# A change to a kernel

A Trainium2 kernel in Tile. Each change is traced through the code before it is run; then its result is given, and at the end why.

## The inputs

From the reference program:

~~~python
D_MODEL = 1024
BATCH = 1
SEQ = 512
DEPTH = 1
A_HEADS = 8
A_KV_HEADS = 2
A_HEAD_DIM = 64
WINDOW = 128
BLOCK = 128
B_HEADS = 8
B_NOPE_DIM = 64
B_ROPE_DIM = 32
B_V_DIM = 64
B_Q_RANK = 768
B_KV_RANK = 256
ROPE_THETA = 10000.0
N_GROUPS = 4
EXPERTS_PER_GROUP = 8
N_EXPERTS = N_GROUPS * EXPERTS_PER_GROUP
EXPERT_FF = 256
TOP_K_IN_GROUP = 2
LN_EPS = 1e-5
RMS_EPS = 1e-6
DEEPNORM_ALPHA = (2 * DEPTH) ** 0.25
DEEPNORM_BETA = (8 * DEPTH) ** -0.25
A_Q_COLS = A_HEADS * A_HEAD_DIM
A_KV_COLS = A_KV_HEADS * A_HEAD_DIM
A_WIDTH = A_HEADS * A_HEAD_DIM
B_WIDTH = B_HEADS * B_V_DIM
MIX_WIDTH = A_WIDTH + B_WIDTH
IN_SPLITS = (A_Q_COLS,
             A_Q_COLS + A_KV_COLS,
             A_Q_COLS + 2 * A_KV_COLS,
             A_Q_COLS + 2 * A_KV_COLS + B_Q_RANK,
             A_Q_COLS + 2 * A_KV_COLS + B_Q_RANK + B_KV_RANK)
IN_COLS = A_Q_COLS + 2 * A_KV_COLS + B_Q_RANK + B_KV_RANK + B_ROPE_DIM
NEG_BIG = -1e30
_drawn_inputs = setup_inputs
def setup_inputs(seed: int = 0) -> dict:
    key = jax.random.key(seed)
    ks = jax.random.split(key, 26)
    L, D = DEPTH, D_MODEL
    f32 = jnp.float32
    def nrm(k, shape, scale):
        return jax.random.normal(k, shape, f32) * scale
    offs = jax.random.randint(ks[1], (BATCH, 1), 0, 4096, dtype=jnp.int32)
    positions = jnp.arange(SEQ, dtype=jnp.int32)[None, :] + offs
    return {
        "x": nrm(ks[0], (BATCH, SEQ, D), 1.0),
        "positions": positions,
        "ln_emb_g": 1.0 + nrm(ks[2], (D,), 0.02),
        "ln_emb_b": nrm(ks[3], (D,), 0.02),
        "w_in": nrm(ks[4], (L, D, IN_COLS), D ** -0.5),
        "a_sink": nrm(ks[5], (L, A_HEADS), 1.0),
        "q_a_norm_g": 1.0 + nrm(ks[6], (L, B_Q_RANK), 0.02),
        "w_q_b": nrm(ks[7], (L, B_Q_RANK, B_HEADS * (B_NOPE_DIM + B_ROPE_DIM)), B_Q_RANK ** -0.5),
        "kv_a_norm_g": 1.0 + nrm(ks[8], (L, B_KV_RANK), 0.02),
        "w_kv_b": nrm(ks[9], (L, B_KV_RANK, B_HEADS * (B_NOPE_DIM + B_V_DIM)), B_KV_RANK ** -0.5),
        "out_norm_a_g": 1.0 + nrm(ks[10], (L, A_WIDTH), 0.02),
        "out_norm_b_g": 1.0 + nrm(ks[11], (L, B_WIDTH), 0.02),
        "w_out": nrm(ks[12], (L, MIX_WIDTH, D), MIX_WIDTH ** -0.5 * DEEPNORM_BETA),
        "ln_attn_g": 1.0 + nrm(ks[13], (L, D), 0.02),
        "ln_attn_b": nrm(ks[14], (L, D), 0.02),
        "w_group": nrm(ks[15], (L, D, N_GROUPS), D ** -0.5),
        "b_group": nrm(ks[16], (L, N_GROUPS), 0.01),
        "w_expert": nrm(ks[17], (L, D, N_EXPERTS), D ** -0.5),
        "b_expert": nrm(ks[18], (L, N_EXPERTS), 0.01),
        "w_gate": nrm(ks[19], (L, N_EXPERTS, D, EXPERT_FF), D ** -0.5),
        "w_up": nrm(ks[20], (L, N_EXPERTS, D, EXPERT_FF), D ** -0.5),
        "w_down": nrm(ks[21], (L, N_EXPERTS, EXPERT_FF, D), EXPERT_FF ** -0.5 * DEEPNORM_BETA),
        "ln_ffn_g": 1.0 + nrm(ks[22], (L, D), 0.02),
        "ln_ffn_b": nrm(ks[23], (L, D), 0.02),
    }
def setup_inputs(seed=0):
    import zlib
    import numpy as np
    out = dict(_drawn_inputs(seed))
    spreads = {}
    factors = {'a_sink': 8.0,
     'q_a_norm_g': 5.322,
     'kv_a_norm_g': 4.053,
     'out_norm_a_g': 42.89,
     'out_norm_b_g': 45.474,
     'b_group': 27.894,
     'b_expert': 8.0,
     'ln_ffn_g': 22.529,
     'ln_ffn_b': 23.212}
    for name, (base, spread) in spreads.items():
        noise = np.random.default_rng([zlib.crc32(name.encode()), seed]).standard_normal(out[name].shape)
        drawn = base * np.exp(spread * noise) if base else spread * noise
        out[name] = __import__('jax').numpy.asarray(drawn.astype(out[name].dtype))
    for name, factor in factors.items():
        out[name] = (out[name] * factor).astype(out[name].dtype)
    return out
~~~

## The kernel

This version passes the check below. Parts that the changes do not touch are left out, as marked.

~~~python
from collections import deque
from contextlib import ExitStack
import numpy as np
import concourse.bass as bass
import concourse.bacc as bacc
import concourse.tile as tile
from concourse.bass import ds
from concourse import mybir
from concourse.bass_utils import run_bass_kernel_spmd
F32 = mybir.dt.float32
F32R = mybir.dt.float32r
BF16 = mybir.dt.bfloat16
# ... lines 13 to 17 left out
P = 128
S = 512
D = 1024
NT = S // P
NK = D // P
H = 8
NE = 32
FF = 256
CAP = 64
# ... lines 27 to 59 left out
def build(tc, A, out):
    nc = tc.nc
    V, SC, PO, PE, SY = nc.vector, nc.scalar, nc.gpsimd, nc.tensor, nc.sync
    top = ExitStack()
    def pool(stack, name, bufs=1, side="left", space=None):
# ... lines 65 to 76 left out
    with top:
# ... lines 78 to 85 left out
        m1 = pool(top, "m1")
# ... lines 87 to 102 left out
        def load_x(t):
            x_ = lp.tile([P, D], F32, name="xt", bufs=3)
            for i in range(2):
                SY.dma_start(out=x_[:, 512 * i:512 * i + 512], in_=A["x"][0, t * P:(t + 1) * P, 512 * i:512 * i + 512])
            xs.append(x_)
        def bvec(pl, src, n, name):
            t = pl.tile([P, n], F32, name=name)
            SY.dma_start(out=t, in_=src.partition_broadcast(P))
            return t
        geT = cp.tile([P, 2, NK], F32, name="geT")
        SC.dma_start(out=cst, in_=A["cst"][:, :C_KEEP])
        SC.dma_start(out=geT, in_=A["ge_T"])
# ... lines 115 to 117 left out
        def chunk_load(pieces):
            nch[0] += 1
            n = sum(w for _, w in pieces)
            hs = []
            for q in range(4):
# ... lines 123 to 127 left out
                for c0, w in pieces:
                    SY.dma_start(out=wf[:, :, o:o + w],
                                 in_=A["w_in"][0, 256 * q:256 * q + 256, c0:c0 + w]
# ... lines 131 to 134 left out
                else:
                    wfs.append(wf)
                hs.append((wh, wl))
# ... lines 138 to 145 left out
        def rsqrt(dst, src, mul, eps, post=None):
            n = dst.shape[-1]
            t = small.tile([P, n], F32, name="rsq_t")
            V.tensor_scalar(t, src, mul, eps, ALU.mult, ALU.add)
            if post is None:
                PO.tensor_tensor(dst, t, mhalf[:, :n], ALU.pow)
            else:
                t2 = small.tile([P, n], F32, name="rsq_t2")
                PO.tensor_tensor(t2, t, mhalf[:, :n], ALU.pow)
                V.tensor_scalar(dst, t2, post, None, ALU.mult)
        def ln_stats(src, eps=LN_EPS):
            st = small.tile([P, 2, 6], F32, name="ln_st")
            for i in range(2):
                V.bn_stats(st[:, i, :], src[:, 512 * i:512 * i + 512])
# ... lines 160 to 164 left out
        def split(src, hi, lo, ev=None):
            r = SC.copy(hi, src).ins
            (ev or V).tensor_tensor(lo, src, f32v(hi), ALU.subtract)
            return r
        def mm3(ps, ah, al, bh, bl, first, last):
            PE.matmul(ps, ah, bh, start=first, stop=False)
            PE.matmul(ps, ah, bl, start=False, stop=False)
            PE.matmul(ps, al, bh, start=False, stop=last)
        ps = pool(top, "ps", bufs=1, space=bass.MemoryType.PSUM)
        def pmm():
            return ps.tile([P, 512], F32, name="pmm", bufs=2)
        def pwo():
            return ps.tile([P, 512], F32, name="pwo", bufs=2)
        def ptr(dt=F32):
            return ps.tile([P, 512], dt, name="ptr", bufs=2)
        def pac():
            return ps.tile([P, 512], F32, name="pac", bufs=1)
        over = []
        def psd(kind):
            tag = {"sum": "pwo", "turn": "ptr" if over else "psd", "logit": "pac" if over else "psd"}.get(kind, "psd")
            return ps.tile([P, 512], F32, name="psd", tag=tag, bufs=2 if tag in ("ptr", "pwo") else 1)
# ... lines 186 to 189 left out
        hth = hpl.tile([P, NK, S], F32R, name="hth")
        htl = hpl.tile([P, NK, S], F32R, name="htl")
        chunks = []
        chunks.append(chunk_load([(768, 512)]))
# ... lines 194 to 211 left out
        def scaled_x(t, kk):
            rs, nb = nrm[t]
            sl = slice(512 * kk, 512 * kk + 512)
            SC.activation(z[t][:, sl], xs[t][:, sl], AF.Identity, scale=rs, bias=nb)
        def turn_x(t, kk):
            pt = ptr()
            for k in range(4):
                PE.transpose(pt[:, k * P:(k + 1) * P], z[t][:, (4 * kk + k) * P:(4 * kk + k + 1) * P], ident)
            tur[t, kk] = pt, lp.tile([P, 4, P], F32, name="hf", bufs=2)
        def gain_x(t, kk, ks, eng):
            pt, hf = tur[t, kk]
            for k in ks:
                g_, b_ = [geT[:, i, 4 * kk + k:4 * kk + k + 1] for i in range(2)]
                if eng is SC:
                    SC.activation(hf[:, k], pt[:, k * P:(k + 1) * P], AF.Identity, scale=g_, bias=b_)
# ... lines 227 to 240 left out
        def first_mm(t, a_, q, l):
            for k in (2 * q, 2 * q + 1):
                PE.matmul(first[t], a_[:, k, t * P:(t + 1) * P], chunks[0][1][q][l][:, k % 2],
                          start=(begun[t] == 0), stop=(begun[t] == 3 * NK - 1))
                begun[t] += 1
        with tc.manual_schedule(engines={V.engine, SC.engine, PE.engine, PO.engine}):
# ... lines 247 to 315 left out
        SY.dma_start(out=cst2, in_=A["cst"][:, C_INVA:])
        posi = tp.tile([P, NT], I32, name="posi")
        SY.dma_start(out=posi, in_=A["positions"][0].rearrange("(t p) -> p t", p=P))
# ... lines 319 to 342 left out
        SC.activation(cs, ang, AF.Sin, bias=hpi, scale=-1.0)
# ... lines 344 to 354 left out
        def rope(dst, src, tab, t, nh, n, scr, scale=None):
# ... lines 356 to 360 left out
            if scale is None:
                V.tensor_tensor(t1, src, cb, ALU.mult)
            else:
                V.scalar_tensor_tensor(t1, src, scale, cb, ALU.mult, ALU.mult)
            for j in range(2):
                sb = st[:, t, j, :].unsqueeze(1).to_broadcast([P, nh, n])
                sl = slice(j * n, j * n + n)
                so = slice((1 - j) * n, (1 - j) * n + n)
                if scale is None:
                    V.tensor_tensor(t2[:, :, sl], src[:, :, so], sb, ALU.mult)
                else:
                    V.scalar_tensor_tensor(t2[:, :, sl], src[:, :, so], scale, sb, ALU.mult, ALU.mult)
            PO.tensor_tensor(dst, t1, t2, ALU.add)
        nsink = bvec(cp, A["a_sink"][0], H, "nsink")
        V.tensor_scalar(nsink, nsink, -1.0, None, ALU.mult)
        rbias = cp.tile([P, 36], F32, name="rbias")
        SY.dma_start(out=rbias[:, 0:4], in_=A["b_group"][0].partition_broadcast(P))
        SY.dma_start(out=rbias[:, 4:36], in_=A["b_expert"][0].partition_broadcast(P))
# ... lines 379 to 382 left out
        SY.dma_start(out=gq, in_=A["q_a_norm_g"][0].rearrange("(k p) -> p k", p=P))
        SY.dma_start(out=gkv, in_=A["kv_a_norm_g"][0].rearrange("(k p) -> p k", p=P))
        SY.dma_start(out=gob, in_=A["out_norm_b_g"][0].rearrange("(k p) -> p k", p=P))
        SY.dma_start(out=goa, in_=A["out_norm_a_g"][0].rearrange("(k p) -> p k", p=P))
# ... lines 387 to 389 left out
        PO.memset(zr, 0.0)
        setup.close()
        def wprep(pl, dram, g, nk, c0, n, nw=6 * 384):
            hi, lo = [pl.tile([P, nw], F32R, name=nm)[:, :nk * n].rearrange("p (a b) -> p a b", a=nk)
                      for nm in ("w2h", "w2l")]
            for k in range(nk):
                wf = w2a.tile([P, 512], F32, name="wf2", bufs=3)
                SY.dma_start(out=wf[:, :n], in_=dram[k * P:(k + 1) * P, c0:c0 + n])
                SC.activation(hi[:, k, :], wf[:, :n], AF.Copy, scale=g[:, k:k + 1])
# ... lines 399 to 401 left out
        cth = cqp.tile([P, 8, S], F32R, name="cth")
        ctl = cqp.tile([P, 8, S], F32R, name="ctl")
# ... lines 404 to 421 left out
        def low_rank(t, pp, kk):
# ... lines 423 to 425 left out
            for k in range(4):
                PE.transpose(pt[:, k * P:(k + 1) * P], cq_[:, k * P:(k + 1) * P], ident)
# ... lines 428 to 442 left out
        for t, pp in chunk(chunk_load([(1792, 32), (512, 256)])):
# ... lines 444 to 452 left out
            for i in range(4):
                PE.transpose(pt[:, i * P:(i + 1) * P],
# ... lines 455 to 460 left out
        for i in range(2 * S // P):
            SY.dma_start(out=yd[i * P:(i + 1) * P, :].rearrange("p (a b) -> p a b", a=4),
                         in_=zr.unsqueeze(1).to_broadcast([P, 4, 256]))
        for t, pp in chunk(qc):
# ... lines 465 to 468 left out
            for hh in range(2):
                pt = ptr(F32R)
                for i in range(4):
                    PE.transpose(pt[:, i * P:(i + 1) * P],
# ... lines 473 to 475 left out
            if t == 1:
                with tc.issue_after(mark):
                    kv0 = wprep(w2a, A["w_kv_b"][0], gkv, 2, 0, 512, 1024)
# ... lines 479 to 481 left out
        kth = bp.tile([96, H, S], F32R, name="kth")
        ktl = bp.tile([96, H, S], F32R, name="ktl")
        qth = bp.tile([96, H, S], F32R, name="qth")
        qtl = bp.tile([96, H, S], F32R, name="qtl")
# ... lines 486 to 489 left out
        def heads(src, hi, lo, c, t):
            pt = ptr()
            for i in range(4):
                PE.transpose(pt[:96, i * P:(i + 1) * P], src[:, i, :], ident)
# ... lines 494 to 497 left out
        for c in range(2):
            wh, wl = kv0 if c == 0 else wprep(w2, A["w_kv_b"][0], gkv, 2, 512 * c, 512)
            if c:
                for dst, nm in zip(lgb, ("ln_emb_g", "ln_emb_b")):
                    SY.dma_start(out=dst, in_=A[nm].rearrange("(a b) -> a b", a=2).partition_broadcast(P))
            for t in range(NT):
                ts_ = slice(t * P, (t + 1) * P)
                kt_ = scr.tile([P, 4, 96], F32, name="ktok")
                PO.tensor_copy(kt_[:, :, 64:96], krr[t].unsqueeze(1).to_broadcast([P, 4, 32]))
# ... lines 507 to 515 left out
        for c in range(2):
            wh, wl = wprep(w2, A["w_q_b"][0], gq, 6, 384 * c, 384)
            for t in range(NT):
# ... lines 519 to 526 left out
                rope(qt_[:, :, 64:96], pv[:, :, 64:96], tabb, t, 4, 16, scr, scale=rq[t][:, 0:1])
# ... lines 528 to 534 left out
        woh_ = [m2.tile([P, 2, D], F32R, name=f"wobh{i}", tag=f"gu4{i}") for i in range(2)]
        woh = [woh_[k // 2][:, k % 2] for k in range(4)]
        wol_ = m2.tile([P, 2, D], F32R, name="wobl", tag="gu00")
        wol = [wol_[:, i] for i in range(2)]
        wol += [m2.tile([P, D], F32R, name=f"wobl{i}", tag=f"gu01{i}") for i in range(2)]
# ... lines 540 to 544 left out
        PO.tensor_copy(va, va0)
        mask = scr.tile([P, 384], F32, name="mask", bufs=1)
        SY.dma_start(out=mask, in_=A["cst"][:, C_MASK:C_MASK + 384])
        def wout(hi, lo, r0, g, stage):
            for k in range(4):
                wf = stage(k)
                SY.dma_start(out=wf, in_=A["w_out"][0, r0 + k * P:r0 + (k + 1) * P, :])
                SC.activation(hi[k], wf, AF.Copy, scale=g[:, k:k + 1])
                V.scalar_tensor_tensor(lo[k], wf, g[:, k:k + 1], f32v(hi[k]), ALU.mult, ALU.subtract)
                yield
        def project(t, oh, ol, sums, wo):
            woh, wol = wo
            for c in range(2):
                pp = pwo()
                for k in range(4):
                    mm3(pp, oh[k], ol[k], woh[k][:, 512 * c:512 * c + 512],
                        wol[k][:, 512 * c:512 * c + 512], k == 0, k == 3)
                    if k == 1:
                        if c == 0:
                            sp = psd("sum")
                            for q, s1 in enumerate(sums):
                                PE.matmul(sp[:, 0:1], s1, iota1[:, 0:1], start=(q == 0), stop=(q == len(sums) - 1))
# ... lines 567 to 589 left out
        def scores_b(t, h):
# ... lines 591 to 595 left out
            pr = scr.tile([P, S + 1], F32, name="pr", bufs=3)
            den = small.tile([P, 1], F32, name="den")
            exps_.append(SC.activation(pr[:, :S], sp, AF.Exp, bias=nm, accum_out=den).ins)
            return normed(pr, den, S, SC if t % 2 else V)
        def scores_a(t, h):
# ... lines 601 to 605 left out
            PE.matmul(sp[:, :nk], qa[t][:, h, :], kah[:, g, k0 * P:k1 * P], start=True, stop=False)
            PE.matmul(sp[:, :nk], qa[t][:, h, :], kal[:, g, k0 * P:k1 * P], start=False, stop=True)
# ... lines 608 to 611 left out
            PO.tensor_copy(sm[:, nk:nk + 1], nsink[:, h:h + 1])
            pr = scr.tile([P, S + 1], F32, name="pr", bufs=3)
            den = small.tile([P, 1], F32, name="den")
            SC.activation(pr[:, :nk + 1], sm[:, :nk + 1], AF.Exp, bias=nm, scale=-1.0, accum_out=den)
            return normed(pr, den, nk, SC if h // 4 else V)
        def probs_t(pr, dest, ev):
            n = dest.shape[1]
            pt = ptr()
            for k in range(n):
                PE.transpose(pt[:, k * P:(k + 1) * P], pr[:, k * P:(k + 1) * P], ident)
# ... lines 622 to 635 left out
        wob = wout(woh, wol, 512, gob, lambda k: m3.tile([P, D], F32, name="wfo", tag=f"dn0{k % 2}"))
# ... lines 637 to 643 left out
        def out_b(tp, hp, pT):
            po = pac()
            for k in range(NT):
                for j in range(2):
                    PE.matmul(po[64 * j:64 * j + 64, :2 * P], vb[k][:, 2 * hp + j, :],
# ... lines 649 to 657 left out
            ohs, ols, s1 = ob[tp]
            for i in range(2):
                split(pv[:, i], ohs[i][:, hp], ols[i][:, hp])
            if hp == 0:
                SC.activation(s1, pv, AF.Square)
            else:
                sq = tpb.tile([P, 2, P], F32, name="bsq", bufs=2)
                SC.activation(sq, pv, AF.Square)
                V.tensor_tensor(s1, s1, sq, ALU.add)
            if hp == 3:
                for i in range(2):
                    side.append(project(2 * tp + i, [ohs[i][:, k] for k in range(4)], [ols[i][:, k] for k in range(4)],
                                        [s1[:, i]], (woh, wol)))
# ... lines 671 to 685 left out
        pieces = {0: (m2, m3), 1: (m4, m4), 2: (m1, m1), 3: (m6, m6), 4: (m2, None)}
        RING = 6
        def src(w, e):
            w = w[ds(e, 1)] if not isinstance(e, int) else w[e:e + 1]
            return w.rearrange("o p a b -> p (o a) b")
        def load_gu(e, slot, i, eng=SY):
            gus = []
            for tag, j, n in gu_tiles(slot, i):
                gus += load_blocks(e, slot, tag, j, n, eng)
            return gus
        def load_blocks(e, slot, tag, j, n, eng=SY):
            gu = pieces[slot][0].tile([P, n, 2 * FF], F32, name="w_" + tag, tag=tag)
            eng.dma_start(out=gu, in_=src(A["w_gu"], e)[:, j:j + n])
            return [gu[:, j] for j in range(n)]
        def gu_tiles(slot, i):
            if i == 1 and slot < 2:
                return [(f"gu{slot}1{q}", 4 + 2 * q, 2) for q in range(2)]
# ... lines 703 to 711 stand in the diff
                        ws[i].update(zip(range(j, j + n), load_blocks(e + i, slots[i], tag, j, n)))
            return [[w[j] for j in range(NK)] for w in ws]
        def load_dn(e, slot, eng=SY):
            if slot < 2:
                dn = [pieces[slot][1].tile([P, 2, 512], F32, name=f"w_dn{slot}{n}", tag=f"dn{slot}{n}") for n in range(2)]
                for n in range(2):
                    eng.dma_start(out=dn[n], in_=src(A["w_dn"], e)[:, 2 * n:2 * n + 2])
                return dn
# ... lines 720 to 725 stand in the diff
            return (gu0, dn0), (gu1, dn1)
        als = ExitStack()
        rp_ = pool(ats, "route", side="right")
        wop = pool(als, "woa")
        woah, woal = [[x_[:, k] for k in range(4)] for x_ in
                      [wop.tile([P, 4, D], F32R, name=nm) for nm in ("woah", "woal")]]
        wf3 = [m6.tile([P, 2, D], F32, name=f"wf3{i}", tag=f"gu3{i}") for i in range(2)]
        woa = woah, woal
        for _ in wout(woah, woal, 0, goa, lambda k: wf3[k // 2][:, k % 2]):
            pass
        lngb = m6.tile([P, 2, D], F32, name="lngb", tag="dn3")
        for i, nm in enumerate(("ln_attn_g", "ln_attn_b")):
            SY.dma_start(out=lngb[:, i], in_=A[nm][0].partition_broadcast(P))
        lg2, lb2 = lngb[:, 0], lngb[:, 1]
        gbT = rl_.tile([P, 2, NK], F32, name="gbT")
        SY.dma_start(out=gbT, in_=A["gb_T"])
        wr = rl_.tile([P, NK, 36], F32, name="wr")
        SY.dma_start(out=wr[:, :, 0:4], in_=A["w_group"][0].rearrange("(k p) g -> p k g", p=P))
        SY.dma_start(out=wr[:, :, 4:36], in_=A["w_expert"][0].rearrange("(k p) g -> p k g", p=P))
        trif = rp_.tile([P, P], F32, name="trif")
        SY.dma_start(out=trif, in_=A["cst"][:, C_TRI:C_TRI + P])
# ... lines 747 to 752 left out
        def sums():
# ... lines 754 to 757 left out
            for i, w_ in enumerate((wg, wb)):
                PO.tensor_tensor(w_, wr, gbT[:, i].unsqueeze(2).to_broadcast([P, NK, 36]), ALU.mult)
                V.tensor_reduce(ws_[:, i], w_.rearrange("p a b -> p b a"), AX.X, ALU.add)
            pgb = psd("sums")
            PE.matmul(pgb[:, 0:72], trif, ws_.rearrange("p a b -> p (a b)"), start=True, stop=True)
# ... lines 763 to 765 left out
        def rt_(n, nm, bufs=2):
            return rl_.tile([P, n], F32, name=nm, bufs=bufs)
        h2 = {}
        wk = []
        tl = [{} for _ in range(NT)]
        def count(t):
            pc = tl[t]["pc"] = psd("count")
            for u in range(t):
                PE.matmul(pc[:, 0:NE], onesb, Mb[u], start=(u == 0), stop=False)
            PE.matmul(pc[:, 0:NE], tri, Mb[t], start=(t == 0), stop=True)
# ... lines 776 to 780 left out
        def norm_tiles(t):
            d = tl[t]
            d["zt"] = [z[t][:, hs_(i)] for i in range(2)]
            d["hT"] = [rp_.tile([P, 512], F32, name="h2T", bufs=3) for _ in range(2)]
# ... lines 785 to 792 left out
        def norm_three(t):
# ... lines 794 to 796 left out
            for i in range(2):
                zt = d["zt"][i]
                SC.activation(zt, z[t][:, hs_(i)], AF.Identity, scale=d["rs"], bias=nb)
                V.tensor_tensor(zt, zt, lg2[:, hs_(i)], ALU.mult)
                PO.tensor_tensor(zt, zt, lb2[:, hs_(i)], ALU.add)
        def turn(t, i, ev=SC.copy):
            d = tl[t]
            pt = psd("turn")
            for k in range(4):
                PE.transpose(pt[:, k * P:(k + 1) * P], d["zt"][i][:, k * P:(k + 1) * P], ident)
            ev(d["hT"][i], pt)
        def keep(t, i):
            SC.dma_start(out=hd[t * P:(t + 1) * P, hs_(i)], in_=tl[t]["zt"][i])
        def logits(t, i):
            d = tl[t]
            if i == 0:
                d["pl"] = psd("logit" if t == NT - 1 else "other")
            for k in range(4 * i, 4 * i + 4):
                w = wg[:, k, :] if t >= NT - 2 else wr[:, k, :]
                PE.matmul(d["pl"][:, 0:36], d["hT"][i][:, k % 4 * P:k % 4 * P + P], w, start=(k == 0), stop=(k == NK - 1))
# ... lines 817 to 862 left out
        def exps(t):
# ... lines 864 to 869 left out
            SC.activation(ge, d["lgt"][:, 0:4], AF.Exp, bias=gn, accum_out=gs_)
# ... lines 871 to 873 left out
        def weights(t):
            d = tl[t]
            M1, M2, gs_, e2 = d["M1"], d["M2"], d["gs"], d["e2"]
            dn = rt_(1, "dn")
            V.scalar_tensor_tensor(dn, e2, 1.0, gs_, ALU.add, ALU.mult)
            w2 = rt_(2, "w2")
            V.reciprocal(w2[:, 0:1], dn)
# ... lines 881 to 886 left out
        def overflow():
            pn = psd("count")
            for u in range(NT):
                PE.matmul(pn[:, 0:NE], onesb, Mb[u], start=(u == 0), stop=(u == NT - 1))
            pm_ = rt_(NE // 2, "pm", 1)
            V.tensor_reduce(pm_, pn[:, 0:NE].rearrange("p (a b) -> p a b", b=2), AX.X, ALU.max)
            ge_ = wk[0].tile([P, NE // 2, 7], F32, name="pge", tag="hid", bufs=1)
# ... lines 894 to 940 left out
        def select(pos, sl):
            n = pos.shape[-1]
            V.tensor_tensor(sl, pos.unsqueeze(2).to_broadcast([P, n, CAP]),
                            iota1.unsqueeze(1).to_broadcast([P, n, CAP]), ALU.is_equal)
            return sl.rearrange("p a b -> p (a b)")
        def sel0_(t):
            select(posm[t][:, 0:4], sel0[t].rearrange("p (a b) -> p a b", a=4))
        def select_tile(p, t):
            return select(posm[t][:, 2 * p:2 * p + 4], wk[0].tile([P, 4, CAP], F32R, name="sel", bufs=8))
        def weights_of(p):
            return [cmb[t][:, 2 * p:2 * p + 2] for t in range(NT)]
        def places_mm(pi, sel, cms, ts):
            n = len(cms)
            for t in ts:
                for u, cm in enumerate(cms):
                    PE.matmul(pi[:, 6 * u:6 * u + 6], sel[t][:, P * u:P * u + P], cm[t].rearrange("p a b -> p (a b)"),
                              start=(t == 0 and u == 0), stop=(t == NT - 1 and u == n - 1))
        def places_rows(pi, n, w, s):
            row, wsl, of, tt, fr = [wk[0].tile([P, 2], F32, name=nm, bufs=3) for nm in ("row", "wsl", "of", "idt", "idf")]
            idx, tok = [wk[0].tile([P, 2], I32, name=nm, bufs=3) for nm in ("idx", "tok")]
# ... lines 961 to 970 left out
        def places_weights(pi, pls, w, s, o):
            n = len(pls)
            wsl = pls[0]["both"]
            pis = wk[0].tile([P, 2, 6], F32, name="pis", bufs=2)
# ... lines 975 to 982 left out
        def fetch(p, pl):
            xg = pl["xg"] = hp.tile([P, D], F32, name="xg", tag=f"z{p % NT}")
            PO.indirect_dma_start(out=xg, out_offset=None, in_=hd, in_offset=bass.IndirectOffsetOnAxis(ap=pl["tok"], axis=0),
                                  bounds_check=S - 1, oob_is_err=False)
        po_a = {}
        def out_a(t, quad, pT, k0, nk):
            if quad == 0:
                po_a[t] = pac()
            po = po_a[t]
            for k in range(nk):
                for g in range(2):
                    PE.matmul(po[64 * g:64 * g + 64, 2 * P * quad:2 * P * quad + 2 * P], va[:, k0 + k, 64 * g:64 * g + 64],
                              pT[g][:, k].rearrange("p a b -> p (a b)"), start=(k == 0), stop=(k == nk - 1))
            if quad:
                side.append(finish_a(t, po))
# ... lines 998 to 1014 left out
        over.append(1)
        while side:
            tick(4)
        everything = tc.manual_schedule(engines={V.engine, SC.engine, SY.engine, PE.engine, PO.engine})
# ... lines 1019 to 1025 left out
        def wout_h(c, after=lambda k: None):
            pp = pwo()
            for k in range(4):
                PE.matmul(pp, oh[:, k, :], woah[k][:, hs_(c)], start=(k == 0), stop=False)
                PE.matmul(pp, oh[:, k, :], woal[k][:, hs_(c)], start=False, stop=False)
                after(k)
            return pp
        def wout_l(c, pp):
            for k in range(4):
                PE.matmul(pp, ol[:, k, :], woah[k][:, hs_(c)], start=False, stop=(k == 3))
# ... lines 1036 to 1038 left out
        gk, sels = [], {}
        def gather(t, qs):
            for q in qs:
                if t == 0:
                    gk.append(ps.tile([P, 4, P], F32, name="p_g", tag="pmm", bufs=2))
                for k in range(4):
                    j = 4 * q + k
                    PE.matmul(gk[q][:, k], z[t][:, P * j:P * j + P], f32v(sel0[t])[:, :P],
                              start=(t == 0 and k == 0), stop=(t == NT - 1 and k == 3))
        def scaled(t, i):
            d = tl[t]
            SC.activation(d["zt"][i], z[t][:, hs_(i)], AF.Identity, scale=d["rs"], bias=d["nb"])
# ... lines 1051 to 1054 left out
        def gain(t, i, eng):
            eng.tensor_tensor(tl[t]["zt"][i], tl[t]["zt"][i], lg2[:, hs_(i)], ALU.mult)
# ... lines 1057 to 1069 left out
        def sumsq(k):
            if k == 1:
                sp.append(psd("sum"))
                for q in range(4):
                    PE.matmul(sp[0][:, 0:1], sq[:, q], iota1[:, 0:1], start=(q == 0), stop=(q == 3))
# ... lines 1075 to 1099 left out
        wk.append(pool(top, "work2", bufs=2))
        sel0.extend(wk[0].tile([P, 4 * CAP], F32R, name="sel", bufs=8) for t in range(1, NT))
# ... lines 1102 to 1126 left out
        gain(b, 1, V)
# ... lines 1128 to 1132 left out
        gain(b, 0, V)
# ... lines 1134 to 1137 left out
        xT0 = wk[0].tile([P, NK, P], F32, name="xT", bufs=3)
# ... lines 1139 to 1145 left out
        pieces.update({4: (m2, m7), 5: (m5, m5)})
        def columns(pl, j2, xT, tag="pmm"):
            pt = ps.tile([P, 4, P], F32, name="p_x", tag=tag, bufs=2 if tag in ("pmm", "pwo") else 1)
            for k in range(4):
                PE.transpose(pt[:, k], pl["xg"][:, P * (4 * j2 + k):P * (4 * j2 + k) + P], ident)
            (V.tensor_copy if j2 else SC.copy)(xT[:, 4 * j2:4 * j2 + 4], pt)
            if j2:
                SC.mul(pl["xg"], pl["xg"], pl["of"])
        def new_xT():
            return wk[0].tile([P, NK, P], F32, name="xT", bufs=3)
        def new_gates(tag="ptr"):
            return ps.tile([P, 2 * FF], F32, name="p_gu", tag=tag, bufs=2)
        def gates(pg, xT, ws, order=range(NK), n0=0, n1=NK):
            for n in range(n0, n1):
                j = order[n]
                for i in range(2):
                    PE.matmul(pg[64 * i:64 * i + 64], xT[:, j, 64 * i:64 * i + 64], ws[i][0][j], start=(n == 0), stop=(n == NK - 1))
        def gated(pg, meanwhile=lambda i: None):
            hid = wk[0].tile([P, FF], F32, name="hid", bufs=1)
            SC.activation(hid, pg[:, :FF], AF.Silu)
            V.tensor_tensor(hid, hid, pg[:, FF:], ALU.mult)
            meanwhile(0)
            pt = ps.tile([P, 4, P], F32, name="p_t", tag="pac", bufs=1)
            for j in range(2):
                PE.transpose(pt[:, j, :], hid[:, P * j:P * j + P], ident)
            hT = wk[0].tile([P, 2, P], F32, name="hidT", bufs=1)
            V.tensor_copy(hT, pt[:, :2])
            meanwhile(1)
            return hT
        def down(hT, ws, put, between=None):
            pys = []
            for n in range(2):
                py = ps.tile([P, 512], F32, name="p_y", tag="pwo", bufs=2)
                for j in range(2):
                    for i in range(2):
                        r = PE.matmul(py[64 * i:64 * i + 64, :], hT[:, j, 64 * i:64 * i + 64],
                                      ws[i][1][n][:, j], start=(j == 0), stop=(j == 1))
                pys.append(py)
                if not between:
                    put(slice(512 * n, 512 * n + 512), py)
            if between:
                between()
                for n in range(2):
                    put(slice(512 * n, 512 * n + 512), pys[n])
            return r.ins
        def scatter(pl):
            PO.indirect_dma_start(out=yd, out_offset=bass.IndirectOffsetOnAxis(ap=pl["idx"], axis=0),
                                  in_=pl["xg"], in_offset=None, bounds_check=2 * S - 1, oob_is_err=False)
        def leave_rows(hT, ws, pl, between=None):
            def put(sl, py):
                y = pl["xg"][:, sl]
                V.scalar_tensor_tensor(y, py, pl["wsl"], y, ALU.mult, ALU.add)
            r = down(hT, ws, put, between)
            scatter(pl)
            return r
        def slots(p):
            return (2 * p) % RING, (2 * p + 1) % RING
        NP = NE // 2
        gu2, dn2 = load_gus(2, 2), load_dn(2, 2)
        h2["w0"] = [(gu, load_dn(i, i)) for i, gu in enumerate(h2["w0"])]
        gu5, dn5 = load_gus(5, 5), load_dn(5, 5)
        dn4 = load_dn(4, 4)
        dn3 = load_dn(3, 3)
        ws = {0: h2["w0"], 1: ((gu2, dn2), (h2["gu3"], dn3)), 2: ((h2["gu4"], dn4), (gu5, dn5))}
        def last_places(i, sel):
            se = [s_[:, P * i:P * i + P] for s_ in sel]
# ... lines 1212 to 1228 stand in the diff
        def ring4(slot, nm):
            ts = [ring(slot, f"gu{i}", [P, 2, D], F32, f"{nm}{i}") for i in range(2)]
            return [ts[t // 2][:, t % 2] for t in range(NT)]
        def halves(t):
            return [[t[k][:, 512 * n:512 * n + 512] for n in range(2)] for k in range(2)]
        def weighted(p, hT, y2):
            wsl, xg = plc[p]["wsl"], plc[p]["xg"]
            def put(sl, py):
                n = sl.start // 512
# ... lines 1238 to 1245 stand in the diff
            pi = ps.tile([P, 512], F32, name="p_i", tag="psd", bufs=1)
            places_mm(pi, sels[g], [weights_of(2 * g + u) for u in range(2)], range(NT))
            for u, pl in enumerate(places_end(pi, 2)):
                plc[2 * g + u] = pl
# ... lines 1250 to 1263 stand in the diff
            pg = new_gates()
            if p == 0:
                order = 4, 5, 6, 7, 0, 1, 2, 3
                gates(pg, xT, ws[p], order, 0, 1)
                first_rows(0, sel0)
                routing_end()
                gates(pg, xT, ws[p], order, 1)
# ... lines 1271 to 1277 stand in the diff
            SC.mul(plc[p]["xg"], plc[p]["xg"], plc[p]["of"])
        def first_rows(g, sel):
            pi = psd("places")
            for t in range(NT):
                for u in range(2):
                    PE.matmul(pi[:, 2 * u:2 * u + 2], sel[t][:, P * u:P * u + P], cmb[t][:, 4 * g + 2 * u:4 * g + 2 * u + 2, 0],
                              start=(t == 0 and u == 0), stop=(t == NT - 1 and u == 1))
            for u, pl in enumerate(places_rows(pi, 2, 2, 1)):
                plc[2 * g + u] = pl
            for q in ((1, 0), (2, 3))[g]:
                fetch(q, plc[q])
        def routing_end():
            sels[1] = [select_tile(2, t) for t in range(NT)]
            for t in (1, a, b):
                exps(t)
            silu = wk[0].tile([P, 1], F32, name="silu", bufs=1)
# ... lines 1294 to 1296 left out
                weights(t)
        xT = xT0
        for p in range(NP - 1):
            nx = new_xT()
            def meanwhile(i):
                if p == 0:
                    if i == 0:
                        first_rows(1, sels[1])
                    return
                columns(plc[p + 1], i, nx)
                if i == 1:
                    if p == 1:
                        group(2)
                    elif p == 5:
                        overflow()
# ... lines 1312 to 1318 stand in the diff
                residual(0)
                for u, sel in ((0, sel0), (2, sels[1])):
                    pi = psd("places")
                    places_mm(pi, sel, [weights_of(u + v) for v in range(2)], range(NT))
                    places_weights(pi, [plc[u], plc[u + 1]], 6, 3, 1)
            last = run_pair(p, xT, meanwhile, None if p else between)
            if p == 0:
                group_sel(2)
            elif p == 1:
                group_sel(3)
                fetch(4, plc[4])
                fetch(5, plc[5])
            else:
                if p % 2 == 0 and p // 2 + 3 < NP // 2:
                    group_sel(p // 2 + 3)
                if p + 4 < NP:
                    fetch(p + 4, plc[p + 4])
            if p == 4:
                PO.memset(gb, 0.0)
                for i, nm in enumerate(("ln_ffn_g", "ln_ffn_b")):
                    SY.dma_start(out=gb[0:P:32, i], in_=A[nm][0].partition_broadcast(4))
# ... lines 1340 to 1343 left out
            xT = nx
        everything.__exit__(None, None, None)
        free = slots(NP - 3)
        nmax = nc.values_load(cnti[0:1, NP:NP + 1], min_val=0, max_val=S // CAP)
        with tc.If(nmax > 0):
            with tc.For_i(0, NP) as p_:
                more = nc.values_load(cnti[0:1, ds(p_, 1)], min_val=0, max_val=S // CAP)
                off = wk[0].tile([P, 1], F32, name="off", bufs=1)
                V.memset(off, 0.0)
                with tc.For_i(0, more) as r_:
                    V.tensor_scalar(off, off, float(CAP), None, ALU.add)
                    pos2, cmb2 = [], []
                    for t in range(NT):
                        a_ = wk[0].tile([P, 2], F32, name=f"pos2{t}", bufs=1)
                        V.tensor_copy(a_, posm[t][:, ds(p_ * 2, 2)])
                        V.tensor_scalar(a_, a_, off, None, ALU.subtract)
                        b_ = wk[0].tile([P, 2, 3], F32R, name=f"cmb2{t}", bufs=1)
                        V.tensor_copy(b_, f32v(cmb[t])[:, ds(p_ * 2, 2)])
                        pos2.append(a_)
                        cmb2.append(b_)
                    sel2 = [select(pos2[t], wk[0].tile([P, 4, CAP], F32R, name="sel", bufs=8)[:, :2]) for t in range(NT)]
                    pi = ps.tile([P, 512], F32, name="p_i", tag="psd", bufs=1)
# ... lines 1366 to 1370 left out
                        columns(pl, j2, xT2, "pwo")
                    w_ = load_pair(p_ * 2, free, PO)
                    pg = new_gates("pwo")
                    gates(pg, xT2, w_)
                    leave_rows(gated(pg), w_, pl)
        top.enter_context(tc.manual_schedule(engines={V.engine, SC.engine, SY.engine, PE.engine, PO.engine}))
        s0, s1 = free
        rows0, rows1 = ring4(s0, "rows0"), ring4(s1, "rows1")
        def half(a, t, n):
            return a[t][:, 512 * n:512 * n + 512]
        def rows_add(t, n, eng):
            eng.tensor_tensor(half(rows0, t, n), half(rows0, t, n), half(rows1, t, n), ALU.add)
        for t in range(NT):
            for k, r in enumerate((rows0, rows1)):
                SY.dma_start(out=r[t], in_=yd[S * k + t * P:S * k + (t + 1) * P, :])
# ... lines 1386 to 1399 stand in the diff
            for n in range(2):
                V.tensor_tensor_reduce(half(rows0, t, n), pzs[t, n], half(rows0, t, n), 1.0, 0.0, ALU.add, ALU.add, sm[:, n:n + 1])
            V.tensor_scalar(nm, sm[:, 0:1], sm[:, 1:2], -1.0 / D, ALU.add, ALU.mult)
        def square(t):
            sm, nm, sq, rs, nb = st[t]
            jk = wk[0].tile([P, D], BF16, name="jk", tag="xT", bufs=3)
            SC.activation(jk, rows0[t], AF.Square, bias=nm, accum_out=sq)
        def factor(t, shift):
            sm, nm, sq, rs, nb = st[t]
            rsqrt(rs, sq, 1.0 / D, LN_EPS)
            if shift:
                PO.tensor_tensor(nb, nm, rs, ALU.mult)
        def scale(t):
            sm, nm, sq, rs, nb = st[t]
            for n in range(2):
                SC.activation(half(rows1, t, n), half(rows0, t, n), AF.Identity, scale=rs, bias=nb)
        def gain(t):
            for n in range(2):
                V.tensor_tensor(half(rows1, t, n), half(rows1, t, n), half(gbs, 0, n), ALU.mult)
        def gain_first(t):
            nm = st[t][1]
            for n in range(2):
                V.scalar_tensor_tensor(half(rows1, t, n), half(rows0, t, n), nm, half(gbs, 0, n), ALU.add, ALU.mult)
        def scale_bias(t):
            rs = st[t][3]
            for n in range(2):
                V.scalar_tensor_tensor(half(rows1, t, n), half(rows1, t, n), rs, half(gbs, 1, n), ALU.mult, ALU.add)
                leave(t, n)
        def bias(t):
            for n in range(2):
                V.tensor_tensor(half(rows1, t, n), half(rows1, t, n), half(gbs, 1, n), ALU.add)
                leave(t, n)
# ... lines 1432 to 1461 stand in the diff
        gain_first(3)
        scale_bias(3)
_INS = ["x", "positions", "ln_emb_g", "ln_emb_b", "w_in", "a_sink", "q_a_norm_g", "w_q_b", "kv_a_norm_g", "w_kv_b",
        "out_norm_a_g", "out_norm_b_g", "w_out", "ln_attn_g", "ln_attn_b", "w_group", "b_group", "w_expert",
        "b_expert", "ln_ffn_g", "ln_ffn_b"]
def kernel(**inputs):
    nc = bacc.Bacc("TRN2", target_bir_lowering=False, num_devices=1)
    arrays, aps = {}, {}
    def give(name, a):
        a = np.ascontiguousarray(a)
        arrays[f"in_{name}"] = a
        aps[name] = nc.dram_tensor(f"in_{name}", a.shape, mybir.dt.from_np(a.dtype), kind="ExternalInput").ap()
    for name in _INS:
        if name not in ("w_out", "out_norm_a_g"):
            give(name, inputs[name])
# ... lines 1477 to 1480 left out
    give("w_dn", np.asarray(inputs["w_down"])[0].reshape(NE, 2, P, 2, 512).transpose(0, 2, 3, 1, 4).reshape(NE, P, 4, 512))
    w_out = np.asarray(inputs["w_out"])
    heads = w_out[:, :512].reshape(1, 2, 4, 64, D).transpose(0, 2, 1, 3, 4).reshape(1, 512, D)
# ... lines 1484 to 1488 left out
    out = nc.dram_tensor("out", (1, S, D), F32, kind="ExternalOutput").ap()
# ... lines 1490 to 1493 left out
~~~

## The check

Each version is built for the chip and then run in the instruction-level simulator with its race detector on. The run must end, and the outputs must be finite and agree with the reference within bounds. A version can fail by a data race, a semaphore race, a deadlock, NaN or inf, wrong values, a read of memory that it has not written, or a refusal by the build. The simulator fills memory that was never written with NaN and refuses most reads of bytes that still belong to an earlier tile. Tile gives a tile its slot at its first write; tiles of one tag take their slots in the order in which the code first writes them, while other ready work may be reordered; a deadlock over slots is found when the kernel is built. The race detector takes semaphore waits and drains, with what follows from them, as order. Queue order serves between TensorE's matmuls and transposes, except in the row-tile case below; on another engine it does not order a compute instruction's write after an earlier compute instruction's read, whatever the distance. It also counts as data races, when nothing orders them, two engines on one PSUM bank and 32-partition quadrant, reads included; two matmuls from different row tiles of one tiling mode into one bank and quadrant; and two Pool instructions in which different Q7 cores both read or both write the same 16 partitions, the cores being counted from each operand's start partition. A wait on an engine's compute instruction covers its earlier compute instructions. Most reads of SBUF or PSUM bytes last written under another tensor's name are refused, padding included.

## Change 1, to the kernel above

~~~diff
--- before.py
+++ after.py
@@ -703,9 +703,9 @@
             return [(f"gu{slot}{i}", 4 * i, 4)]
         def load_gus(e, slot, eng=SY):
             return load_gu(e, slot, 0, eng) + load_gu(e, slot, 1, eng)
-        def load_turns(e, slots):
+        def load_turns(e, slots, order):
             ws = [{}, {}]
-            for h in (1, 0):
+            for h in order:
                 for ts in zip(*[gu_tiles(sl, h) for sl in slots]):
                     for i in range(2):
                         tag, j, n = ts[i]
@@ -720,6 +720,14 @@
             dn = pieces[slot][1].tile([P, 4, 512], F32, name=f"w_dn{slot}", tag=f"dn{slot}")
             eng.dma_start(out=dn, in_=src(A["w_dn"], e))
             return [dn[:, 0:2], dn[:, 2:4]]
+        def load_dns(e, slots):
+            dns = [[], []]
+            for n in range(2):
+                for i in range(2):
+                    dn = pieces[slots[i]][1].tile([P, 2, 512], F32, name=f"w_dn{slots[i]}{n}", tag=f"dn{slots[i]}{n}")
+                    SY.dma_start(out=dn, in_=src(A["w_dn"], e + i)[:, 2 * n:2 * n + 2])
+                    dns[i].append(dn)
+            return dns
         def load_pair(e0, slots, eng=SY):
             gu0, gu1 = [load_gus(e0 + i, slots[i], eng) for i in range(2)]
             dn0, dn1 = [load_dn(e0 + i, slots[i], eng) for i in range(2)]
@@ -1212,17 +1220,18 @@
             pt = ps.tile([P, S], F32, name="p_t", tag="pac", bufs=1)
             for t in range(NT):
                 PE.transpose(pt[:, t * P:(t + 1) * P], f32v(se[t]), ident)
-            sT = wk[0].tile([P, S], F32R, name="sT", bufs=1)
+            sT = wk[0].tile([P, S], F32R, name="sT", bufs=2)
             SC.copy(sT, pt)
             return sT
         pzs = {}
         tags = {(0, 0): "pmm", (0, 1): "pmm", (1, 0): "psd", (1, 1): "ptr", (2, 0): "ptr", (2, 1): "pac",
                 (3, 0): "pwo", (3, 1): "pwo"}
-        def pz_part(t, n, sT, y2):
+        def pz_part(t, n, q):
             tg = tags[t, n]
-            pzs[t, n] = ps.tile([P, 512], F32, name="pz", tag=tg, bufs=1 if tg in ("psd", "pac") else 2)
+            if q == 0:
+                pzs[t, n] = ps.tile([P, 512], F32, name="pz", tag=tg, bufs=1 if tg in ("psd", "pac") else 2)
             for k in range(2):
-                PE.matmul(pzs[t, n], sT[:, t * P:(t + 1) * P], y2[k][n], start=(k == 0), stop=(k == 1))
+                PE.matmul(pzs[t, n], sTs[q][:, t * P:(t + 1) * P], y2s[q][k][n], start=(q == 0 and k == 0), stop=(q == 1 and k == 1))
         def ring(slot, part, shape, dt, nm):
             pl = pieces[slot][1 if part == "dn" else 0]
             return pl.tile(shape, dt, name=nm, tag=part.replace("gu", f"gu{slot}") if part != "dn" else f"dn{slot}")
@@ -1238,8 +1247,9 @@
                 y = xg[:, sl]
                 V.scalar_tensor_tensor(y, py, wsl, y, ALU.mult, ALU.add)
                 split(y, y2[0][n], y2[1][n])
-            down(hT, ws[p], put)
+            return down(hT, ws[p], put)
         plc = {}
+        y2s = []
         def group_sel(g):
             sels[g] = [select_tile(2 * g, t) for t in range(NT)]
         def group(g):
@@ -1250,14 +1260,15 @@
         def load_next(p):
             if p + 3 < NP:
                 e, (s0, s1) = 2 * p + 6, slots(p + 3)
-                if p == 0:
-                    ws[p + 3] = [(gu, None) for gu in load_turns(e, (s0, s1))]
+                if p == 0 or p + 3 == NP - 1:
+                    ws[p + 3] = [(gu, None) for gu in load_turns(e, (s0, s1), (0, 1) if p else (1, 0))]
                 else:
                     ws[p + 3] = [(load_gus(e, s0), None), (load_gus(e + 1, s1), None)]
         def load_next_dn(p):
             if p + 3 < NP:
                 e, sl = 2 * p + 6, slots(p + 3)
-                ws[p + 3] = [(ws[p + 3][i][0], load_dn(e + i, sl[i])) for i in range(2)]
+                dns = load_dns(e, sl) if p + 3 == NP - 1 else [load_dn(e + i, sl[i]) for i in range(2)]
+                ws[p + 3] = [(ws[p + 3][i][0], dns[i]) for i in range(2)]
         sTs = []
         gb = pool(top, "gain").tile([P, 2, D], F32, name="gb")
         def run_pair(p, xT, meanwhile, between=None):
@@ -1271,7 +1282,12 @@
             else:
                 gates(pg, xT, ws[p])
             load_next(p)
-            r = leave_rows(gated(pg, meanwhile), ws[p], plc[p], between)
+            hT = gated(pg, meanwhile)
+            if p == NP - 2:
+                y2 = ring(slots(p - 1)[0], "dn", [P, 2, D], F32R, "y2")
+                y2s.append(halves([y2[:, k] for k in range(2)]))
+                return weighted(p, hT, y2s[0])
+            r = leave_rows(hT, ws[p], plc[p], between)
             load_next_dn(p)
             return r
         def residual(p):
@@ -1312,7 +1328,7 @@
                     elif p % 2 == 0 and p // 2 + 2 < NP // 2:
                         group(p // 2 + 2)
                     if p == NP - 4:
-                        sTs.append(last_places(1, sels[NP // 2 - 1]))
+                        sTs.extend(last_places(i_, sels[NP // 2 - 1]) for i_ in range(2))
             def between():
                 for i in range(2):
                     columns(plc[1], i, nx)
@@ -1386,14 +1402,21 @@
         p = NP - 1
         pg = new_gates()
         with tc.issue_after(last):
-            gates(pg, xT, ws[p])
+            for t in range(2):
+                for n in range(2):
+                    pz_part(t, n, 0)
+        gates(pg, xT, ws[p])
         hT = gated(pg)
+        for n in range(2):
+            rows_add(0, n, V)
         y2 = [ring(slots(p)[0], f"gu1{k}", [P, D], F32R, "y2") for k in range(2)]
-        y2 = halves(y2)
-        weighted(p, hT, y2)
+        y2s.append(halves(y2))
+        weighted(p, hT, y2s[1])
         for t in range(NT):
             for n in range(2):
-                pz_part(t, n, sTs[0], y2)
+                if t > 1:
+                    pz_part(t, n, 0)
+                pz_part(t, n, 1)
         st = [[small.tile([P, n], F32, name=f"st{t}{i}", bufs=1) for i, n in enumerate((2, 1, 1, 1, 1))] for t in range(NT)]
         def total(t):
             sm, nm, sq, rs, nb = st[t]
@@ -1432,30 +1455,27 @@
         def leave(t, n):
             SY.dma_start(out=out[0, t * P:(t + 1) * P, 512 * n:512 * n + 512], in_=half(rows1, t, n))
         gbs = gb[:, 0], gb[:, 1]
-        for t in range(2):
-            for n in range(2):
-                rows_add(t, n, PO)
+        for n in range(2):
+            rows_add(1, n, V)
         total(0)
         square(0)
         total(1)
         square(1)
         for n in range(2):
             rows_add(2, n, V)
-        factor(0, True)
-        scale(0)
+        factor(0, False)
         total(2)
         square(2)
-        factor(1, True)
-        scale(1)
+        factor(1, False)
         for n in range(2):
             rows_add(3, n, V)
         total(3)
         square(3)
-        gain(0)
-        bias(0)
-        gain(1)
+        gain_first(0)
+        scale_bias(0)
+        gain_first(1)
         factor(2, False)
-        bias(1)
+        scale_bias(1)
         gain_first(2)
         factor(3, False)
         scale_bias(2)
~~~

### Trace

1. The hunks, in order.
   - `load_turns` takes an `order`. `load_dns` is new and writes tags `dn{slot}{n}`, shape [P, 2, 512].
   - `sT` goes from bufs=1 to bufs=2.
   - `pz_part` takes `q`, opens its PSUM tile at q=0 and closes the group at q=1.
   - `weighted` returns the result of `down`. `y2s` is new.
   - `load_next` and `load_next_dn` treat the last pair specially.
   - `run_pair` at p = NP - 2 writes a `y2` of [P, 2, D] F32R through `ring(slots(p - 1)[0], "dn", ...)` and skips the scatter.
   - `last_places` runs for i = 0 and 1.
   - The tail runs four `pz_part(t, n, 0)` calls before the last gates, moves `rows_add` of tiles 0 and 1 to VectorE, and replaces scale/gain/bias by `gain_first`/`scale_bias` for tiles 0 and 1.

2. Slot arithmetic. NP = 16 and RING = 6.
   - slots(12) = (24%6, 25%6) = (0, 1).
   - slots(13) = (2, 3), slots(14) = (4, 5), slots(15) = (0, 1).
   - `free = slots(NP - 3)` = slots(13) = (2, 3).

3. Do the new loads for pair 15 use the right tiles? `load_next(12)` calls `load_turns(30, (0, 1), (0, 1))`. At p=0 the call passes (1, 0), the old order. `load_dns(30, (0, 1))` uses tags dn00, dn10, dn01, dn11. `load_dn` for slot < 2 uses the same tags, pools and shape [P, 2, 512], with the same source halves `2 * n:2 * n + 2`. The result `dns[i]` is a list of two [P, 2, 512] tiles, which `down` indexes as `ws[i][1][n][:, j]`. The earlier owners were pair 12's weights, whose last reads are in `leave_rows` before `load_next_dn(12)`. This agrees.

4. Does the second `last_places` fit? At p = 12, `meanwhile(1)` makes two `p_t` tiles of tag pac, bufs=1. `gated`'s own `pt` of that tag is last read by `V.tensor_copy(hT, pt[:, :2])`, ahead of `meanwhile(1)`. The first `p_t` is read by `SC.copy(sT, pt)` before the second is written. Both `sT` tiles live to the end, and bufs=2 gives each a slot. The growth is 512 × 4 = 2048 bytes per partition. The total cannot be formed from the printed lines.

5. Pair 14 mathematically. `weighted(14, hT, y2s[0])` scales, adds the residual in `xg` and splits into hi and lo halves. No scatter happens, and `sTs[0]` (i=0 of the last group) places the rows through TensorE instead. `halves([y2[:, 0], y2[:, 1]])` gives [k][n] slices of 512 columns, the shape `put` expects. `last` is the return of `down`, an instruction, so `tc.issue_after(last)` has its argument.

6. PSUM at the tail. Tag pmm holds pz(0,0) and pz(0,1), psd holds (1,0), and ptr holds (1,1) beside `pg`, two of two. Then pac is `gated`'s `p_t` followed by (2,1); ptr's third tile (2,0) waits for `pg`, read out in `gated`; pwo holds the two `p_y` tiles, then (3,0) and (3,1). Each group starts only at (q=0, k=0) and stops at (q=1, k=1). Each tile is a whole bank of 512 fp32, so no second group clears its written-bits; the Trainium skill's PSUM page states that such a clear covers the whole bank in the written quadrants. In bank terms it holds together.

7. Who else owns the bytes of the new `y2`? Its tag: `ring(2, "dn", ...)` gives `f"dn{slot}"` = "dn2" in `pieces[2][1]`. `pieces` has `2: (m1, m1)`, and the later update changes only 4 and 5. `m1 = pool(top, "m1")` takes the default `bufs=1`. So "dn2" has one slot. The size is 2 × 1024 × 4 = 8192 bytes, equal to dn's 4 × 512 × 4. Its previous owner is pair 13's dn for expert 26, finished in `leave_rows` of pair 13.

8. Who comes after in that tag? Question: does anything write a "dn2" tile between pair 14 and the last read of `y2s[0]`? After the pair loop comes the overflow block: `w_ = load_pair(p_ * 2, free, PO)` with free = (2, 3). It runs `load_dn(e0 + 0, 2, PO)`, which goes past `if slot < 2` to `dn = pieces[slot][1].tile([P, 4, 512], ..., tag=f"dn{slot}")`, tag "dn2" in m1, written by `eng.dma_start(out=dn, ...)`. So the one slot is demanded again inside the `tc.If`/`For_i` block, whether or not nmax is positive at run time, because the block is traced at build.

9. When can `y2` be given up? Its readers are the matmuls in `pz_part(t, n, 0)` with `y2s[0][k][n]`. All eight calls stand after the overflow block: four in `issue_after(last)` for t = 0, 1, and four in the final loop for t = 2, 3. A tile's release depends on all its accessors, so the slot is not free when the block's `dn` needs its first write.

10. Could those matmuls be drawn ahead of the block? Take `pz_part(2, 1, 0)`. Its bank has tag "pac", bufs=1. The overflow block calls `gated`, whose `p_t` is also "pac" and comes earlier in the code, so it must be first written earlier. `p_t` there is made from `hid`, after `gates(pg, xT2, w_)`, which reads the weights from `load_pair`; moreover the If block is scheduled as one unit. Likewise (3, 0) needs "pwo" after the block's tiles of that tag. Hence: block's dn2 write needs y2's release; y2's release needs pz(2,1); pz(2,1) needs pac after the block; the block needs its own dn2 write. The cycle closes.

11. Why the old code had no such cycle. There the only `y2` was `ring(slots(p)[0], f"gu1{k}", ...)`, slot 0, first written after the block; pair 13's weights in slots 2 and 3 were spent before it. `rows0` and `rows1` in slots 2 and 3 are also first written after it. The new tile alone straddles the block in a slot the block claims.

12. The remaining tail. `gain_first(0)` reads `rows0`, `nm` and `gbs`, all written by then, and `scale_bias` uses `rs` from `factor(t, False)`. (x+nm)·g·rs + b equals the old normalisation. `rows_add` on VectorE reads SBUF only, and Tile orders the accesses. No fault appears here.

13. Weighing: the slot cycle of steps 8 to 10 does not depend on data or schedule and is met while the kernel is built, before any value is computed. The forecast is a deadlock over the single "dn2" slot.

Verdict before the run: it deadlocks (chance of passing: 5 in 100).

### Result

The version deadlocked.

~~~text
DeadlockException: Deadlock detected!
Tile w_dn2_5489 (needed by I-5369, BassTileConditionalBlock from kernel.py::1364) is waiting for a slot of tag 'dn2' of pool 'm1' (bufs=1); all of that tag's slots are held by y2_5337.
If the tiles on a line above must be live at the same time, raise bufs= for their tag or give some of them another tag.
  line 1510, in kernel: with tile.TileContext(nc, schedule_with_timeline_sim=True) as tc:
~~~

## Trying a fix

Steps 7 to 10 found it: y2_5337 holds the one slot of 'dn2' in 'm1' (bufs=1), and w_dn2_5489 of the conditional block I-5369 needs it. The repair puts pair 14's y2 into slot 4's spent "gu40", which the printed block never claims.

~~~diff
--- before.py
+++ after.py
@@ -1285,5 +1285,5 @@
             hT = gated(pg, meanwhile)
             if p == NP - 2:
-                y2 = ring(slots(p - 1)[0], "dn", [P, 2, D], F32R, "y2")
+                y2 = ring(slots(p)[0], "gu0", [P, 2, D], F32R, "y2")
                 y2s.append(halves([y2[:, k] for k in range(2)]))
                 return weighted(p, hT, y2s[0])
~~~

Tag "gu40" holds 8192 bytes, exactly what y2 needs, so space does not grow. Its weights are last read in pair 14's gates, before y2 is written, and no printed later load takes slot 4. The block can then take "dn2". Risks are the early "psd" matmuls, which wait for the block but hold nothing it needs, and users in left-out lines. A pass is likelier than not. Chance of passing: 80 in 100.

The patched version passed the check.

The run confirms that the build finds no slot cycle once `y2` sits in "gu40", and that values and races pass in the simulator; the patched version was not run on a chip. The patch cures the fault for the check, adds no wait on the overflow block's loads and gives up no part of the change. The printed lines show no second tile that needs the same mend. The moved `rows_add` calls and the second `sT` buffer passed only together with the rest.

## Why change 1 failed

The rule behind the message: a tag's tiles are first written in code order, and a tile holds its slot until all its accessors finish. A tile first written before a block, with readers that cannot run until the block has run, therefore must not hold the only slot that the block's own tile needs.

Before the change, pair 14 left its rows through `leave_rows` and the scatter ahead of the block, so nothing live stood in slots 2 and 3 when the block claimed them.

On a chip. The build stops while the instructions are being ordered, so no program exists and nothing reaches a chip.

The trace in hindsight. Steps 7 to 10 decided it, and they hold. One sentence of step 9 is too narrow: the matmuls are not the only readers of `y2`, since `split` in `weighted` reads its high half through `f32v(hi)`, but that read comes before the block and leaves the cycle as it is. The slot numbers, the 8192 bytes, the eight calls and the 2048 bytes of growth recount correctly. Step 4 left the space total open because lines are left out; the patched version keeps the second `sT` buffer and builds, so that doubt is settled. The PSUM grouping of step 6 and the early `rows_add(0, n, V)` calls also stand in the patched version, which passed.

To carry over. When a change places a long-lived tile in a reused ring slot, list every later writer of that exact tag, including a conditional fallback block that reuses "free" slots, and check that the tile's last reader comes before it or can still run before it, or that the tag has another free slot.
